# Final output tile of the last layer: its second-half projection, residual add, layer-norm statistics and store, split into smaller pieces

A Trainium2 kernel in raw Bass, reviewed for correctness before it was run.

## The reference

~~~python
import math
import jax, jax.numpy as jnp
from jax import lax
import numpy as np
D_MODEL = 1024
BATCH = 1
SEQ = 512
DEPTH = 2
DEC_BATCH = 1
DEC_SEQ = 64
PAST_LEN = 256
CHUNK = 64
Q_BLOCK = 128
H_A = 8
HD_A = 64
W_A = H_A * HD_A
H_B = 8
HD_B = 64
W_B = H_B * HD_B
H_IDX = 8
D_IDX = 64
MAX_SELECT = 256
N_BUCKETS = 32
MAX_DISTANCE = 128
LN_EPS = 1e-5
ALPHA = (2 * DEPTH) ** 0.25
BETA = (8 * DEPTH) ** -0.25
SB_SCALE = HD_A ** -0.5
ATT_SCALE = HD_B ** -0.5
SPLIT_SIZES = (W_A, W_A, W_A, W_A, W_B, HD_B, HD_B, W_B, H_IDX * D_IDX, D_IDX, H_IDX, D_MODEL, D_MODEL)
D_IN = 4 * W_A + 2 * W_B + 2 * HD_B + H_IDX * D_IDX + D_IDX + H_IDX + 2 * D_MODEL
kernel_name = 'stickbreak_dsa_hybrid_stream_step'
def layer_norm(x, g, b):
    xf = x.astype(jnp.float32)
    mu = jnp.mean(xf, axis=-1, keepdims=True)
    var = jnp.mean(jnp.square(xf - mu), axis=-1, keepdims=True)
    return ((xf - mu) * lax.rsqrt(var + LN_EPS) * g + b).astype(x.dtype)
def t5_bucket(rel):
    half = N_BUCKETS // 2
    max_exact = half // 2
    n = jnp.abs(rel)
    n_f = jnp.maximum(n, 1).astype(jnp.float32)
    large = max_exact + (jnp.log(n_f / max_exact) / math.log(MAX_DISTANCE / max_exact)
                         * (half - max_exact)).astype(jnp.int32)
    large = jnp.minimum(large, half - 1)
    return jnp.where(rel > 0, half, 0) + jnp.where(n < max_exact, n, large)
def stick_breaking(q, k, v, q_pos, k_pos):
    z = jnp.einsum('bthd,bshd->bhts', q, k).astype(jnp.float32) * SB_SCALE
    before = k_pos[None, :] < q_pos[:, None]
    log_keep = jnp.where(before, jax.nn.log_sigmoid(-z), 0.0)
    later = lax.cumsum(log_keep, axis=3, reverse=True) - log_keep
    a = jnp.where(before, jnp.exp(jax.nn.log_sigmoid(z) + later), 0.0)
    return jnp.einsum('bhts,bshd->bthd', a.astype(v.dtype), v)
def sparse_attention(q, k, v, q_idx, w_idx, k_idx, q_pos, k_pos, rel_bias, n_select):
    admissible = (k_pos[None, :] // CHUNK) <= (q_pos[:, None] // CHUNK)
    head_scores = jax.nn.relu(jnp.einsum('bthi,bsi->bths', q_idx, k_idx).astype(jnp.float32))
    index_score = jnp.einsum('bth,bths->bts', w_idx.astype(jnp.float32), head_scores)
    index_score = jnp.where(admissible[None], index_score, -jnp.inf)
    _, sel = lax.top_k(index_score, n_select)
    sel_pos = k_pos[sel]
    valid = (sel_pos // CHUNK) <= (q_pos[None, :, None] // CHUNK)
    gather = jax.vmap(lambda rows, idx: rows[idx])
    k_sel = gather(k, sel)
    v_sel = gather(v, sel)
    logits = jnp.einsum('bthd,btkd->bhtk', q, k_sel).astype(jnp.float32) * ATT_SCALE
    bias = rel_bias[t5_bucket(sel_pos - q_pos[None, :, None])]
    logits = logits + jnp.moveaxis(bias, 3, 1).astype(jnp.float32)
    logits = jnp.where(valid[:, None], logits, -jnp.inf)
    p = jax.nn.softmax(logits, axis=-1)
    return jnp.einsum('bhtk,btkd->bthd', p.astype(v.dtype), v_sel)
def _to_blocks(a):
    b, t = a.shape[:2]
    return jnp.moveaxis(a.reshape(b, t // Q_BLOCK, Q_BLOCK, *a.shape[2:]), 1, 0)
def _from_blocks(a):
    a = jnp.moveaxis(a, 0, 1)
    return a.reshape(a.shape[0], a.shape[1] * a.shape[2], *a.shape[3:])
def _blockwise(fn, q_arrays, q_pos):
    xs = tuple(_to_blocks(a) for a in q_arrays) + (q_pos.reshape(-1, Q_BLOCK),)
    return _from_blocks(lax.map(lambda args: fn(*args), xs))
def _split_points():
    return [int(c) for c in np.cumsum(SPLIT_SIZES)[:-1]]
def trunk_layer(x, past, q_pos, k_pos, blocked, n_select, w_in, b_in, w_pa, w_pb, w_out, ln_g, ln_b, rel_bias):
    b, t, _ = x.shape
    proj = x @ w_in + b_in
    (q_a, k_a, v_a, g_a, q_b, k_b, v_b, g_b, q_i, k_i, w_i, r_a, r_b) = jnp.split(proj, _split_points(), axis=-1)
    q_a = q_a.reshape(b, t, H_A, HD_A)
    k_a = k_a.reshape(b, t, H_A, HD_A)
    v_a = v_a.reshape(b, t, H_A, HD_A)
    q_b = q_b.reshape(b, t, H_B, HD_B)
    q_i = q_i.reshape(b, t, H_IDX, D_IDX)
    new_rows = (k_a, v_a, k_b, v_b, k_i)
    if past is not None:
        k_a, v_a, k_b, v_b, k_i = (jnp.concatenate([p, n], axis=1) for p, n in zip(past, new_rows))
    if blocked:
        y_a = _blockwise(lambda qa, qp: stick_breaking(qa, k_a, v_a, qp, k_pos), (q_a,), q_pos)
        y_b = _blockwise(lambda qb, qi, wi, qp: sparse_attention(qb, k_b, v_b, qi, wi, k_i, qp, k_pos, rel_bias, n_select),
                         (q_b, q_i, w_i), q_pos)
    else:
        y_a = stick_breaking(q_a, k_a, v_a, q_pos, k_pos)
        y_b = sparse_attention(q_b, k_b, v_b, q_i, w_i, k_i, q_pos, k_pos, rel_bias, n_select)
    y_a = y_a.reshape(b, t, W_A) * jax.nn.silu(g_a)
    y_b = y_b.reshape(b, t, W_B) * jax.nn.silu(g_b)
    merged = jax.nn.sigmoid(r_a) * (y_a @ w_pa) + jax.nn.sigmoid(r_b) * (y_b @ w_pb)
    x = layer_norm(ALPHA * x + merged @ w_out, ln_g, ln_b)
    return x, new_rows
def setup_inputs(seed: int = 0) -> dict:
    key = jax.random.key(seed)
    ks = jax.random.split(key, 18)
    nrm = jax.random.normal
    f32 = jnp.float32
    col_scale = jnp.concatenate([jnp.full((n,), s, f32) for n, s in zip(
        SPLIT_SIZES, (1.0, 1.0, BETA, 1.0, 1.0, 1.0, BETA, 1.0, 1.0, 1.0, 1.0, 1.0, 1.0))])
    return {
        'x_prompt': nrm(ks[0], (BATCH, SEQ, D_MODEL), f32),
        'x_sample': nrm(ks[1], (DEC_BATCH, DEC_SEQ, D_MODEL), f32),
        'cache_sb_k': nrm(ks[2], (DEPTH, DEC_BATCH, PAST_LEN, H_A, HD_A), f32),
        'cache_sb_v': BETA * nrm(ks[3], (DEPTH, DEC_BATCH, PAST_LEN, H_A, HD_A), f32),
        'cache_dsa_k': nrm(ks[4], (DEPTH, DEC_BATCH, PAST_LEN, HD_B), f32),
        'cache_dsa_v': BETA * nrm(ks[5], (DEPTH, DEC_BATCH, PAST_LEN, HD_B), f32),
        'cache_idx_k': nrm(ks[6], (DEPTH, DEC_BATCH, PAST_LEN, D_IDX), f32),
        'ln_in_g': 1.0 + 0.02 * nrm(ks[7], (D_MODEL,), f32),
        'ln_in_b': 0.02 * nrm(ks[8], (D_MODEL,), f32),
        'w_in': nrm(ks[9], (DEPTH, D_MODEL, D_IN), f32) * (D_MODEL ** -0.5) * col_scale,
        'b_in': 0.02 * nrm(ks[10], (DEPTH, D_IN), f32),
        'w_proj_a': nrm(ks[11], (DEPTH, W_A, D_MODEL), f32) * (W_A ** -0.5),
        'w_proj_b': nrm(ks[12], (DEPTH, W_B, D_MODEL), f32) * (W_B ** -0.5),
        'w_out': nrm(ks[13], (DEPTH, D_MODEL, D_MODEL), f32) * (D_MODEL ** -0.5) * BETA,
        'ln_g': 1.0 + 0.02 * nrm(ks[14], (DEPTH, D_MODEL), f32),
        'ln_b': 0.02 * nrm(ks[15], (DEPTH, D_MODEL), f32),
        'rel_bias': 0.2 * nrm(ks[16], (N_BUCKETS, H_B), f32),
    }
def reference(x_prompt, x_sample, cache_sb_k, cache_sb_v, cache_dsa_k, cache_dsa_v, cache_idx_k,
              ln_in_g, ln_in_b, w_in, b_in, w_proj_a, w_proj_b, w_out, ln_g, ln_b, rel_bias):
    seq = x_prompt.shape[1]
    dec_seq = x_sample.shape[1]
    past_len = cache_sb_k.shape[2]
    pos_prompt = jnp.arange(seq, dtype=jnp.int32)
    pos_keys_s = jnp.arange(past_len + dec_seq, dtype=jnp.int32)
    pos_query_s = pos_keys_s[past_len:]
    n_sel_prompt = min(MAX_SELECT, seq // 4)
    n_sel_sample = min(MAX_SELECT, (past_len + dec_seq) // 4)
    hp = layer_norm(x_prompt, ln_in_g, ln_in_b)
    hs = layer_norm(x_sample, ln_in_g, ln_in_b)
    rows_p, rows_s = [], []
    for layer in range(DEPTH):
        weights = (w_in[layer], b_in[layer], w_proj_a[layer], w_proj_b[layer], w_out[layer],
                   ln_g[layer], ln_b[layer], rel_bias)
        hp, new_p = trunk_layer(hp, None, pos_prompt, pos_prompt, True, n_sel_prompt, *weights)
        past = (cache_sb_k[layer], cache_sb_v[layer], cache_dsa_k[layer], cache_dsa_v[layer], cache_idx_k[layer])
        hs, new_s = trunk_layer(hs, past, pos_query_s, pos_keys_s, False, n_sel_sample, *weights)
        rows_p.append(new_p)
        rows_s.append(new_s)
    new_sb_k_p, new_sb_v_p, new_dsa_k_p, new_dsa_v_p, new_idx_k_p = (jnp.stack(r) for r in zip(*rows_p))
    new_sb_k_s, new_sb_v_s, new_dsa_k_s, new_dsa_v_s, new_idx_k_s = (jnp.stack(r) for r in zip(*rows_s))
    return (hp, hs, new_sb_k_p, new_sb_v_p, new_dsa_k_p, new_dsa_v_p, new_idx_k_p,
            new_sb_k_s, new_sb_v_s, new_dsa_k_s, new_dsa_v_s, new_idx_k_s)
_drawn_inputs = setup_inputs
def setup_inputs(seed=0):
    import zlib
    import numpy as np
    out = dict(_drawn_inputs(seed))
    spreads = {}
    factors = {'cache_sb_k': 8.0,
     'cache_sb_v': 8.0,
     'cache_dsa_k': 5.506,
     'cache_dsa_v': 4.447,
     'cache_idx_k': 4.958,
     'ln_in_g': 2.79,
     'ln_in_b': 2.923,
     'w_proj_b': 3.886,
     'rel_bias': 8.0}
    for name, (base, spread) in spreads.items():
        noise = np.random.default_rng([zlib.crc32(name.encode()), seed]).standard_normal(out[name].shape)
        drawn = base * np.exp(spread * noise) if base else spread * noise
        out[name] = __import__('jax').numpy.asarray(drawn.astype(out[name].dtype))
    for name, factor in factors.items():
        out[name] = (out[name] * factor).astype(out[name].dtype)
    return out
~~~

## The kernel before

This version passed the check below.

Parts that the change does not touch are left out, as marked.

~~~python
import numpy as np
import concourse.bass as bass
from concourse import mybir
from contextlib import ExitStack
D = 1024
DEPTH = 2
SEQ = 512
DEC = 64
PAST = 256
TOK = DEC + SEQ
KEYS = PAST + TOK
NH = 8
HD = 64
W = NH * HD
D_IN = 4 * W + 2 * W + 2 * HD + W + HD + NH + 2 * D
CHUNK = 64
ALPHA = (2 * DEPTH) ** 0.25
LN_EPS = 1e-5
SCALE = HD ** -0.5
N_BUCKETS = 32
MAX_DISTANCE = 128
K8 = D // 128
HALF = TOK // 2
PAIRS = NH // 2
NEG = -1.0e30
SP_CLAMP = 40.0
TAKEN = -3.4e38
BARRED = -3.3e38
TAKEN_BELOW = -3.35e38
SEL_PROMPT = min(256, SEQ // 4)
SEL_SAMPLE = min(256, (PAST + DEC) // 4)
REL = 384
C_QA, C_KA, C_VA, C_GA = 0, W, 2 * W, 3 * W
C_QB = 4 * W
C_KB = C_QB + W
C_GB = C_KB + 2 * HD
C_QI = C_GB + W
C_KI = C_QI + W
C_RA = C_KI + HD + NH
C_RB = C_RA + D
UNITS = ([("KI", 0)] + [("QI", m) for m in range(4)] + [("KV", 0)]
# ... lines 42 to 44 left out
NU = len(UNITS)
U = {x: n for n, x in enumerate(UNITS)}
N_WO = U[("WO", 0)]
N_G = U[("GB", 0)]
N_QA = U[("QA", 0)]
CHUNKS = ([("KI", 0, 1), ("QI", 0, 2), ("QI", 1, 2), ("KV", 0, 1)]
# ... lines 51 to 53 left out
NC = len(CHUNKS)
assert NC % 2 == 0 and NU % 2 == 0
FIRST_UNIT = [sum(c[2] for c in CHUNKS[:n]) for n in range(NC + 1)]
DMAS = [2 if c[0] == "PR" else 1 for c in CHUNKS]
SLOT_DMAS = [sum(DMAS[n] for n in range(s, NC, 2)) for s in range(2)]
CHUNK_OF = [n for n, c in enumerate(CHUNKS) for _ in range(c[2])]
# ... lines 60 to 63 left out
GROUP = []
for _k, _m in UNITS[:T0]:
    GROUP.append(GROUP[-1] + (2 if UNITS[len(GROUP) - 1][0] == "PR" else 1) if GROUP else 0)
NG = GROUP[-1] + 2
assert NG % 2 == 0
SUMS = ("A21+A22", "S1-A11", "A12-S2", "A11-A21")
ST_LEFT = ("A11", "S2", "A12", "S1", "S4", "S3", "A22")
ST_BANK = (0, 1, 0, 2, 3, 4, 5)
QUARTERS = []
# ... lines 73 to 75 left out
Q_WO = len(QUARTERS)
QUARTERS += [("WO", q, i) for q in range(4) for i in range(2)]
NQ = len(QUARTERS)
N_USED = NQ - 2
QAT = {x: n for n, x in enumerate(QUARTERS)}
N_PAIR = 2 * (4 - J0)
PR_BANK = (0, 4)
# ... lines 83 to 86 left out
BANK_USES = []
# ... lines 88 to 90 left out
BANK_AT = {x: n for n, x in enumerate(BANK_USES)}
# ... lines 92 to 100 left out
N_EV = act_evacs(N_WO)
def norm_order(L):
    return (4, 0, 1, 2, 3) if L == DEPTH else (0, 1, 2, 3, 4)
BIAS_COL = {"QA": 0, "KA": 4, "VA": 8, "GA": 12, "QB": 16, "KV": 20, "GB": 21, "QI": 25, "KI": 29, "RA": 30, "RB": 38}
NBIAS = 46
TILES = [(128 * i, 128) for i in range(4)] + [(SEQ, DEC)]
QI_AT = 128
FIRST_PAIR = 256
PROMPT_I = [3, 2, 1]
IDX = [("p", i) for i in PROMPT_I] + [("s", 0)]
N_IDX = len(IDX)
BT_ORDER = IDX + [("p", 0)]
N_B = len(BT_ORDER) * NH
NBP = N_B // 2
P_SLOTS = 6
QA_GROUPS = [(n, ks) for n in range(8)
             for ks in (((0, 1, 2, 3), (4, 5, 6, 7)) if n in (0, 7) else ((0, 1, 2), (3, 4, 5), (6, 7)))]
QA_HALF_AT = {p: n for p, (n, ks) in enumerate(QA_GROUPS) if ks[-1] == 7}
# ... lines 119 to 123 left out
N_SC = 320 + 256 + 384 + 512
N_MASK = 320 + 128 + 256 + 384 + 512
TR = [("KV", 0)] + [("KA", m) for m in range(4)] + [("VA", m) for m in range(4)]
TR_AFTER = {U[x] + (2 if x[0] == "KV" else 1): j for j, x in enumerate(TR)}
N_TR = len(TR)
RELUS = 5
A_CHUNKS = 3
NP = PAIRS * A_CHUNKS
A_LAG = 3
A_UNITS = 8
Y_ORDER = [4, 5, 6, 7, 0, 1, 2, 3]
A_TILES = ([(3, 0, 512)], [(2, 0, 384), (0, 384, 128)], [(1, 0, 256)])
A_WIDTH = (1024, 1024, 832)
A_ROWS = ([(0, 512), (512, 512)], [(0, 384), (384, 128), (512, 384), (896, 128)],
          [(0, 256), (256, 256), (512, PAST + DEC)])
HALVES_AT = {p: [p - 1] for p in range(A_LAG - 1, NP)} | {NP: [11, 12], NP + 1: [13, 14], NP + 2: [15]}
A_MASK_AT = (0, 128, 256)
S_HALF = (PAST + DEC) // 2
SUMS_AT = {11: (0,), 12: (1, 2, 3), 13: (4,), 14: (5, 6, 7)}
SS_KEYS = (128, 128, DEC)
def build(nc, A, outs):
    f32, f32r, bf16 = mybir.dt.float32, mybir.dt.float32r, mybir.dt.bfloat16
    ALU, ACT, AX = mybir.AluOpType, mybir.ActivationFunctionType, mybir.AxisListType
    (y_prompt, y_sample, sbk_p, sbv_p, dk_p, dv_p, ik_p, sbk_s, sbv_s, dk_s, dv_s, ik_s) = outs
    x_kept = nc.dram_tensor("x_kept", [128, 5 * D], f32, kind="Internal").ap()
    rel_rows_one = nc.dram_tensor("rel_bias_rows_one", [NH, REL], f32, kind="Internal").ap()
    scratch = nc.dram_tensor("rel_bias_rows", [128, NH, REL], f32, kind="Internal").ap()
    ctx = ExitStack()
    with ctx:
        def sb(name, shape, dt):
            return ctx.enter_context(nc.sbuf_tensor(name, shape, dt))
        def sem(name):
            return ctx.enter_context(nc.semaphore(name))
        with nc.sbuf_tensor("t1_hi", [128, 4, HALF], f32r) as t1_hi, nc.sbuf_tensor("t1_lo", [128, 4, HALF], f32r) as t1_lo, \
                nc.sbuf_tensor("t3_hi", [128, 4, HALF], f32r) as t3_hi, nc.sbuf_tensor("t4_lo", [128, 4, HALF], f32r) as t4_lo:
            pass
        with nc.sbuf_tensor("q_hi", [128, 4, TOK], f32r) as q_hi, nc.sbuf_tensor("q_lo", [128, 4, TOK], f32r) as q_lo:
# ... lines 161 to 168 left out
        with nc.sbuf_tensor("w_sums", [128, 4, 4, 128], f32) as w_sums:
            pass
        with nc.sbuf_tensor("first_sums", [128, 2, 4, 128], f32), nc.sbuf_tensor("t24", [128, 4, HALF], f32) as t24:
# ... lines 172 to 176 left out
        before_s = sb("before_s", [128, PAST + DEC], bf16)
        bias_all = sb("bias_all", [128, DEPTH * NBIAS], f32)
        bias = sb("bias", [128, NBIAS], f32)
        bias_q = sb("bias_q", [128, 8], f32)
        with nc.sbuf_tensor("t1", [128, 4, HALF], f32) as t1:
            pass
        with nc.sbuf_tensor("t2_lo", [128, 4, HALF], f32r) as t2_lo:
            pass
        ki_nat = sb("ki_nat", [128, 5, HD + NH], f32)
        kv_nat = sb("kv_nat", [128, 7, 128], f32)
        with nc.sbuf_tensor("t3_lo", [128, 4, HALF], f32r) as t3_lo:
            pass
        stage = sb("stage", [128, 2, 640], f32)
        top8 = sb("top8", [128, 2, 8], f32)
        row_min = sb("row_min", [128, P_SLOTS], f32)
        row_sum = sb("row_sum", [128, P_SLOTS], f32)
        row_inv = sb("row_inv", [128, P_SLOTS], f32)
        stats = sb("stats", [128, 5, 12], f32)
        mean_var = sb("mean_var", [128, 5, 2], f32)
        std = sb("std", [128, 5], f32)
        rstd = sb("rstd", [128, 5], f32)
        spare = sb("spare", [128, 1], f32)
        gb_T = sb("gb_T", [128, 16], f32)
        one_eps = sb("one_eps", [128, 3], f32)
        REGION = 19712
        with nc.sbuf_tensor("attn", [128, REGION], f32) as attn:
            pass
        with ExitStack() as layout:
            layout.enter_context(nc.sbuf_tensor("below_keys", [128, PAIRS * SEQ + PAIRS * 2 * DEC + PAIRS * KEYS + 7 * W], f32))
            kb_hi, kb_lo, ki_hi, ki_lo = (layout.enter_context(nc.sbuf_tensor(n, [128, KEYS], f32r))
                                          for n in ("kb_hi", "kb_lo", "ki_hi", "ki_lo"))
        with ExitStack() as layout:
            wo_hi = layout.enter_context(nc.sbuf_tensor("wo_hi", [128, 4, 1024], f32r))
            wo_lo = layout.enter_context(nc.sbuf_tensor("wo_lo", [128, 4, 1024], f32r))
# ... lines 211 to 261 left out
        ps = ctx.enter_context(nc.psum_tensor("ps", [128, 8, 512], f32))
# ... lines 263 to 348 left out
        s_mul = sem("merge_step")
        s_mhi = sem("merged_hi_ready")
        s_mlo = sem("merged_lo_ready")
        s_qhi_w = sem("weight_quarter_hi_ready")
        s_qlo_w = sem("weight_quarter_lo_ready")
        s_qdone = sem("weight_quarter_used")
        s_whi = sem("second_w_out_hi_ready")
        s_wlo = sem("second_w_out_lo_ready")
        s_wsum = sem("weight_sums_ready")
        s_tf = sem("token_sum_steps")
        s_th = sem("token_sum_hi_ready")
        s_st = sem("block_products_combined")
        s_c11 = sem("first_block_out_of_psum")
        s_wo = sem("w_out_tile_done")
        s_res = sem("residual_added")
        s_res_hi = sem("sample_residual_high_parts_added")
        s_bnst = sem("bn_stats_ready")
        s_mv = sem("mean_var_ready")
        s_std = sem("std_ready")
        s_spare = sem("sqrt_table_loaded")
        s_rstd = sem("rstd_ready")
        s_scaled = sem("x_times_g")
        s_x0 = sem("x_first_half_ready")
        s_x = sem("x_second_half_ready")
        s_out = sem("outputs_stored")
        s_kv_st = sem("kv_stored")
        s_ki_st = sem("ki_stored")
        s_ka_st = [sem(f"ka_stored{s}") for s in range(2)]
        s_va_st = sem("va_stored")
        block = ctx.enter_context(nc.Block())
        def w_chunk(c, L):
# ... lines 380 to 382 left out
            if kind == "PR":
                return [(k8[:, 4 * i:4 * i + 4, :],
                         w[slice(L, L + 1), :, 256 * n:256 * n + 256].rearrange("o (k p) c -> p (o k) c", p=128))
                        for i, w in enumerate((A["w_proj_a"], A["w_proj_b"]))]
            if kind == "WO":
                rows_in = slice(512 * (n % 2), 512 * (n % 2) + 512)
                return [(slot[:, :].rearrange("p (k c) -> p k c", k=4),
                         A["w_out"][slice(L, L + 1), rows_in, 512 * (n // 2):512 * (n // 2) + 512]
# ... lines 391 to 451 left out
        def _(sp):
            for t in range(4):
                sp.dma_start(x_nat[:, t, :], A["x_prompt"][0, 128 * t:128 * t + 128]).then_inc(s_xin[t], 16)
            sp.dma_start(x_nat[0:DEC, 4, :], A["x_sample"][0]).then_inc(s_xin[4], 16)
            def weights(c, L):
                if c < 2:
# ... lines 458 to 479 left out
            for L in range(DEPTH):
                for c in range(NC):
# ... lines 482 to 492 left out
                        sp.wait_ge(s_qlo_w, L * NQ)
                        sp.dma_start(bias_near[:, :, :],
                                     bass.AP(scratch.tensor, 127, [[NH * REL - 1, 128], [REL, NH], [1, 256]])).then_inc(s_bn, 16)
                    if c == 2:
                        sp.wait_ge(s_x0, L * 5 + 5)
                        sp.wait_ge(s_x, L * 5 + 5)
                        sp.dma_start(x_kept, x_nat[:, :, :].rearrange("p a n -> p (a n)")).then_inc(s_kept, 16)
                    if CHUNKS[c][0:2] == ("WO", 0):
                        sp.wait_ge(s_qdone, L * N_USED + QAT[("PR", 6, 0)])
                        sp.wait_ge(s_gate, L * 8 + 8)
                        sp.wait_ge(s_kept, L * 16 + 16)
                        sp.dma_start(x_nat[:, :, :].rearrange("p a n -> p (a n)"), x_kept).then_inc(s_back, 16)
            for p, t in enumerate(norm_order(DEPTH)):
                t0, n = TILES[t]
                sp.wait_ge(s_x0, DEPTH * 5 + p + 1)
                sp.wait_ge(s_x, DEPTH * 5 + p + 1)
                sp.dma_start(y_prompt[0, t0:t0 + n] if t < 4 else y_sample[0],
                             x_nat[0:n, t, :]).then_inc(s_out, 16)
            sp.wait_ge(s_out, 80)
        @block.tensor
        def _(pe):
            mm = nc.tensor.matmul
            pe.wait_ge(s_ident, 16)
            pe.wait_ge(s_gbr, 32)
            nc.tensor.transpose(ps[:, 0, 0:16], gb_rows[0:16, :], ident[0:16, 0:16]).then_inc(s_gbt, 1)
            nb = DEPTH * NBIAS
            def keep_warm(times):
                for n in range(times):
                    nc.tensor.transpose(ps[:, 3, 128 * (n % 4):128 * (n % 4) + 128], ident, ident)
            def first_transposes(pair):
                for t in (2 * pair, 2 * pair + 1):
                    keep_warm(6)
                    for b in range(4):
                        i = 4 * pair + b
                        if b % 2 == 0:
                            pe.wait_ge((s_x0, s_x)[b // 2], t + 1)
                        if pair and t % 2 == 0:
                            pe.wait_ge(s_xf, i - 3)
                        for k in (2 * b, 2 * b + 1):
                            at = 256 * (k % 2) + 128 * (t % 2)
                            last = nc.tensor.transpose(ps[:, 4 + b, at:at + 128], x_nat[:, t, 128 * k:128 * k + 128], ident)
                        if t % 2:
                            last.then_inc(s_xt, 1)
# ... lines 536 to 540 left out
            def x_transpose(L, t):
                t0, n = TILES[t]
                for kk in range(2):
                    i = 2 * t + kk
                    pe.wait_ge((s_x0, s_x)[kk], L * 5 + t + 1)
                    if i >= 4:
                        pe.wait_ge(s_xlo if L else s_xf, L * 10 + i - 3)
                    elif L:
                        pe.wait_ge(s_res, (L - 1) * 10 + i + 1)
                    for k in range(4):
                        f = 128 * (4 * kk + k)
# ... lines 552 to 554 left out
            for L in range(DEPTH):
# ... lines 556 to 597 left out
                def front(u, half):
# ... lines 599 to 603 left out
                    if L:
                        pe.wait_ge(s_res, L * 10 - (2 if u == 0 else 0))
                    _, hi, lo = unit_views(u)
                    rows_out = HD + NH if UNITS[u][0] == "KI" else 128
# ... lines 608 to 624 left out
                if L == 0:
                    pe.wait_ge(s_bias, 64 * DEPTH)
                    nc.tensor.transpose(ps[:, 3, 0:nb], bias_rows[0:nb, :], ident[0:nb, 0:nb]).then_inc(s_biasT, 1)
                front(0, 1)
# ... lines 629 to 895 left out
                ST_RIGHT = ((xT_hi[:, first, left], xT_lo[:, first, left]), (t2_hi[:, :, :], t2_lo[:, :, :]),
# ... lines 897 to 920 left out
                        quarter_product(QAT[(kind, J, i)], ps[:, tail_bank(kind, J, ST_BANK[i]), 0:HALF], ST_RIGHT[i],
                                        i == 2).then_inc(s_qdone, 1)
                def merge_products(m):
                    for i in range(2):
                        for half in range(2):
                            cols = slice(HALF * half, HALF * half + HALF)
                            bank_free("PR", m, 2 * i + half)
                            last = quarter_product(QAT[("PR", m, i)], ps[:, tail_bank("PR", m, 2 * i + half), 0:HALF],
                                                   (late_y_hi[:, 4 * i:4 * i + 4, cols], late_y_lo[:, 4 * i:4 * i + 4, cols]))
                        last.then_inc(s_qdone, 1)
                for J in range(J0, 4):
                    pair_products("RA", J)
                    pair_products("RB", J)
                    merge_products(2 * J)
                    merge_products(2 * J + 1)
                def out_products(u, t, bank, first, last_k):
                    t0, nt = TILES[t]
                    _, hi, lo = unit_views(u)
                    q = (u - N_WO) % 4
                    if t == 4:
                        for k in range(2):
                            both = late_m_both[:, 2 * q + k, :]
                            for i, b in enumerate((hi, lo)):
                                last = mm(ps[:, bank, :], both, b[:, k, :],
                                          start=(first and k == 0 and i == 0), stop=(last_k and k == 1 and i == 1),
                                          skip_group_check=True)
                            if u < N_WO + 3:
                                last.then_inc(s_qdone, 1)
                        return last
                    for k in range(2):
                        for i, (a, b) in enumerate(((late_m_hi, hi), (late_m_hi, lo), (late_m_lo, hi))):
                            last = mm(ps[0:nt, bank, :], a[:, 2 * q + k, t0:t0 + nt], b[:, k, :],
                                      start=(first and k == 0 and i == 0), stop=(last_k and k == 1 and i == 2),
                                      skip_group_check=True)
                    return last
                for q in range(4):
                    pe.wait_ge(s_qlo_w, L * NQ + Q_WO + 2 * q + 2)
                    pe.wait_ge(s_mlo, L * 8 + 2 * q + 2)
                    for t in range(5):
                        if q == 0 and t % 2 == 0:
                            pe.wait_ge(s_mul, L * 16 + 13 + t // 2)
                        last = out_products(N_WO + q, t, (4, 5, 6, 7, 0)[t], q == 0, q == 3)
                        if q == 3:
                            last.then_inc(s_wo, 1)
                for p, t in enumerate(norm_order(L + 1)):
                    if p < 2:
                        pe.wait_ge(s_mul, L * 16 + 16)
                    elif p >= 3:
                        pe.wait_ge(s_res, L * 10 + 3 + p)
                    for q in range(4):
                        if p == 0:
                            pe.wait_ge(s_wlo, L * 4 + q + 1)
                        last = out_products(N_WO + 4 + q, t, (1, 2, 3, 1, 2)[p], q == 0, q == 3)
                    last.then_inc(s_wo, 1)
                    if p >= 1 and L + 1 < DEPTH:
                        x_transpose(L + 1, p - 1)
        @block.scalar
        def _(act):
            act_f = nc.scalar.activation
            def head_of(L, u):
                c = CHUNK_OF[u]
                if u == FIRST_UNIT[c]:
                    act.wait_ge(s_arr[c % 2], L * 16 * SLOT_DMAS[c % 2] + 16 * arrived_at(c))
                if u < 2:
                    if L:
                        act.wait_ge(s_wo, L * 10 - 5)
                elif u < T0:
                    act.wait_ge(s_grp, L * NG + groups_through(u - 2))
# ... lines 989 to 1009 left out
            def first_stds(tiles):
                for t in tiles:
                    act.wait_ge(s_mv, t + 1)
                    act_f(std[:, t:t + 1], mean_var[:, t, 1:2], ACT.Sqrt, bias=one_eps[:, 1:2]).then_inc(s_std, 1)
            def first_norm_front():
                first_stds((0, 1))
# ... lines 1016 to 1037 left out
            def norm_front(L):
                for t in range(6):
                    if t < 5:
                        act.wait_ge(s_mv, L * 5 + t + 1)
                        i = norm_order(L)[t]
                        act_f(std[:, i:i + 1], mean_var[:, i, 1:2], ACT.Sqrt, bias=one_eps[:, 1:2]).then_inc(s_std, 1)
                    if L == DEPTH:
                        continue
# ... lines 1046 to 1065 left out
            act.wait_ge(s_biasT, 1)
            act_f(bias_all[:, :], ps[:, 3, 0:DEPTH * NBIAS], ACT.Copy).then_inc(s_biasall, 1)
            act.wait_ge(s_biasall, 1)
            for L in range(DEPTH):
# ... lines 1070 to 1308 left out
                def pair_sigmoids(kind, J, next_quarters):
                    P = pair_of(kind, J)
# ... lines 1311 to 1366 left out
                for Q in range(Q_WO + 4, NQ):
                    quarter_head(Q)
                for u in range(N_WO + 4, NU):
                    head(u)
                norm_front(L + 1)
        @block.vector
        def _(dve):
            v = nc.vector
            v.memset(one_eps[:, 0:1], 1.0).then_inc(s_const_b, 1)
            v.memset(one_eps[:, 1:2], LN_EPS).then_inc(s_const_b, 1)
            v.memset(one_eps[:, 2:3], -SP_CLAMP).then_inc(s_const_b, 1)
            v.memset(bias_rows[:, :], 0.0).then_inc(s_biasz, 1)
            v.memset(x_nat[DEC:128, 4, :], 0.0).then_inc(s_const_b, 1)
            def layer_norm(L, p):
                done = L * 5
                t = norm_order(L)[p]
                dve.wait_ge(s_bnst, L * 10 + 5 + p + 1)
                v.bn_aggr(mean_var[:, t, :], stats[:, t, :]).then_inc(s_mv, 1)
                dve.wait_ge(s_mv, done + p + 1)
                row = x_nat[:, t, :]
                v.scalar_tensor_tensor(row, row, mean_var[:, t, 0:1], gb[:, 0, :], ALU.subtract,
                                       ALU.mult).then_inc(s_scaled, 1)
                dve.wait_ge(s_std, done + p + 1)
                v.reciprocal(rstd[:, t:t + 1], std[:, t:t + 1]).then_inc(s_rstd, 1)
                dve.wait_ge(s_rstd, done + p + 1)
                dve.wait_ge(s_scaled, done - 5 + p + 1)
                for half, signal in ((slice(0, 512), s_x0), (slice(512, D), s_x)):
                    v.scalar_tensor_tensor(x_nat[:, t, half], x_nat[:, t, half], rstd[:, t:t + 1], gb[:, 1, half],
                                           ALU.mult, ALU.add).then_inc(signal, 1)
            def x_rest(L, t):
                t0, n = TILES[t]
                for kk in range(2):
                    i = 2 * t + kk
                    dve.wait_ge(s_xhi, L * 10 + i + 1)
                    hi = xT_hi[:, 4 * kk:4 * kk + 4, t0:t0 + n].bitcast(f32)
                    v.tensor_tensor(xT_lo[:, 4 * kk:4 * kk + 4, t0:t0 + n],
                                    ps[:, 4 + i % 4, 0:4 * n].rearrange("p (k n) -> p k n", k=4), hi,
                                    ALU.subtract).then_inc(s_xlo, 1)
            def first_stats(t):
                dve.wait_ge(s_xin[t], 16)
                for n in range(2):
                    v.bn_stats(stats[:, t, 6 * n:6 * n + 6], x_nat[:, t, 512 * n:512 * n + 512]).then_inc(s_bnst, 1)
                dve.wait_ge(s_bnst, 2 * t + 2)
                v.bn_aggr(mean_var[:, t, :], stats[:, t, :]).then_inc(s_mv, 1)
            def first_norm(t):
                dve.wait_ge(s_std, t + 1)
                v.reciprocal(rstd[:, t:t + 1], std[:, t:t + 1]).then_inc(s_rstd, 1)
                dve.wait_ge(s_rstd, t + 1)
                for half, signal in ((slice(0, 512), s_x0), (slice(512, D), s_x)):
                    v.tensor_scalar(x_nat[:, t, half], x_nat[:, t, half], mean_var[:, t, 0:1], rstd[:, t:t + 1],
                                    ALU.subtract, ALU.mult).then_inc(signal, 1)
            def first_x_rest(i):
                dve.wait_ge(s_xhi, i + 1)
# ... lines 1420 to 1464 left out
            for L in range(DEPTH):
                if L == 0:
# ... lines 1467 to 1470 left out
                    for n in range(2):
                        v.tensor_copy(before[:, 384 + 128 * n:512 + 128 * n], before_f).then_inc(s_const_b, 1)
                        r = slice(64 * n, 64 * n + 64)
                        v.tensor_copy(before_s[r, PAST:PAST + DEC], before_f[r, r]).then_inc(s_const_b, 1)
                    v.tensor_scalar(mask[:, 320:448], admit_f, -1.0, None, ALU.mult).then_inc(s_const_b, 1)
                    dve.wait_ge(s_const_b, 11)
                def query_lo(u):
# ... lines 1478 to 1499 left out
                N_TOP = 2 * (3 * (SEL_PROMPT // 8) + SEL_SAMPLE // 8) + 3
                def accumulate(ti):
# ... lines 1502 to 1504 left out
                    for h in range(NH):
# ... lines 1506 to 1508 left out
                        if h == 0:
                            v.tensor_scalar(acc, relu[0:n, s % RELUS, 0:nk], w, None, ALU.mult).then_inc(s_acc, 1)
                        else:
                            dve.wait_ge(s_acc, L * NH * N_IDX + s)
                            v.scalar_tensor_tensor(acc, relu[0:n, s % RELUS, 0:nk], w, acc, ALU.mult,
                                                   ALU.add).then_inc(s_acc, 1)
                for ti in range(N_IDX):
                    accumulate(ti)
# ... lines 1517 to 1524 left out
                for ti, (kind, i) in enumerate(IDX):
# ... lines 1526 to 1538 left out
                    v.tensor_scalar(mask[0:n, mk:mk + nk], acc, TAKEN_BELOW, -NEG, ALU.is_gt,
                                    ALU.mult).then_inc(s_mask, 1)
                assert n_top == N_TOP
                def masked_logits(s):
# ... lines 1543 to 1553 left out
                def normalise(p):
# ... lines 1555 to 1562 left out
                    for hh in range(2):
                        x = prob[0:n, c + hh, 0:nk]
                        v.tensor_scalar(x, x, row_inv[0:n, c + hh:c + hh + 1], None, ALU.mult).then_inc(s_pn, 1)
                def yb_out(r):
                    ti, m = divmod(2 * r, PAIRS)
# ... lines 1568 to 1571 left out
                def qa_half(n):
# ... lines 1573 to 1576 left out
                    if n % 2 == 0:
                        dve.wait_ge(s_qh, L * PAIRS + m + 1)
                        v.tensor_scalar(q_a[:, m, 0:HALF], ps[:, 7, 0:HALF], SCALE, bias_q[:, m:m + 1], ALU.mult,
                                        ALU.add).then_inc(s_qhev, 1)
                    else:
                        dve.wait_ge(s_grp, L * NG + groups_through(N_QA + m))
# ... lines 1583 to 1586 left out
                        v.tensor_scalar(q_a[:, m, HALF:SEQ], ps[:, 7, 0:SEQ - HALF], SCALE, bias_q[:, m:m + 1],
                                        ALU.mult, ALU.add).then_inc(s_ev, 1)
                def for_both(a):
                    return bass.AP(a.tensor, a.offset, [list(a.ap[0]), [0, 2], list(a.ap[1])])
                late_s = before_s[:, :].rearrange("p (a k) -> p a k", a=2)
                def mask_z(p):
# ... lines 1593 to 1608 left out
                    v.scalar_tensor_tensor(both(sp_slot[p % 3]), ps[:, 0:2, 0:n], SP_CLAMP, late, ALU.min,
                                           ALU.add).then_inc(s_min, 1)
                    if p >= 3:
                        dve.wait_ge(s_at, L * NP + p - 2)
                    if c == 2:
                        v.tensor_tensor(sample(x), ps[:, 0:2, 256:256 + S_HALF], late_s, ALU.add)
                    v.tensor_tensor(both(x), ps[:, 0:2, 0:n], late, ALU.add).then_inc(s_zm, 1)
                def sum_later(p):
                    dve.wait_ge(s_ln, L * NP + p + 1)
# ... lines 1618 to 1624 left out
                def gate_half(n):
# ... lines 1626 to 1635 left out
                    v.tensor_scalar(gate[:, i, HALF * (n % 2):HALF * (n % 2) + HALF], ps[:, 4 + n % 2, 0:HALF],
                                    bias[:, col:col + 1], None, ALU.add).then_inc(s_gh, 1)
                def ya_out(m):
                    dve.wait_ge(s_av, L * NP + A_CHUNKS * m + A_CHUNKS)
# ... lines 1640 to 1683 left out
                def weight_sums(kind, J, steps):
                    P = pair_of(kind, J)
# ... lines 1686 to 1689 left out
                    if 0 in steps:
                        dve.wait_ge(s_arr[c % 2], L * 16 * SLOT_DMAS[c % 2] + 16 * arrived_at(c))
                        if P:
                            dve.wait_ge(s_qlo_w, L * NQ + quarter_of_pair(P - 1) + 4)
                        v.tensor_tensor(s1, a21, a22, ALU.add).then_inc(s_wsum, 1)
                        dve.wait_ge(s_wsum, done + 1)
                        v.tensor_tensor(s2, s1, a11, ALU.subtract).then_inc(s_wsum, 1)
# ... lines 1697 to 1704 left out
                def combine(kind, J, steps):
                    P = pair_of(kind, J)
# ... lines 1707 to 1712 left out
                    if 0 in steps:
# ... lines 1714 to 1722 left out
                        dve.wait_ge(s_st, at + 1)
                        v.tensor_tensor(acc, acc, bank(1), ALU.add).then_inc(s_st, 1)
                    if 1 in steps:
                        dve.wait_ge(s_qdone, q0 + 4)
                        dve.wait_ge(s_st, at + 2)
                        v.tensor_tensor(c12, acc, bank(3), ALU.add).then_inc(s_st, 1)
                        dve.wait_ge(s_qdone, q0 + 5)
                        dve.wait_ge(s_st, at + 3)
                        v.tensor_tensor(c12, c12, bank(4), ALU.add).then_inc(s_st, 1)
                    if 2 in steps:
                        dve.wait_ge(s_qdone, q0 + 6)
                        v.tensor_tensor(acc, acc, bank(5), ALU.add).then_inc(s_st, 1)
                        dve.wait_ge(s_st, at + 5)
                        v.tensor_tensor(c22, acc, bank(3), ALU.add).then_inc(s_st, 1)
                        dve.wait_ge(s_qdone, q0 + 7)
                        v.tensor_tensor(acc, acc, bank(6), ALU.add).then_inc(s_st, 1)
                for r in range(NBP // 2):
                    if 2 * r - 1 in QA_HALF_AT:
# ... lines 1741 to 1777 left out
                for n, i in enumerate(Y_ORDER):
                    dve.wait_ge(s_silu, L * A_UNITS + n + 1)
                    y = qy[:, y_row(i), :]
                    v.tensor_tensor(y, y, gate[:, i, :], ALU.mult).then_inc(s_gate, 1)
                def y_rest(n):
                    i = Y_ORDER[n]
# ... lines 1784 to 1786 left out
                def scale_and_shift_x():
                    dve.wait_ge(s_back, 16)
                    dve.wait_ge(s_gb_in, 32)
                    for t in range(5):
                        row = x_nat[:, t, :]
                        v.tensor_tensor(row, row, gain_in, ALU.mult).then_inc(s_x_in, 1)
                    for t in range(5):
                        row = x_nat[:, t, :]
                        dve.wait_ge(s_x_in, t + 1)
                        v.tensor_tensor(row, row, shift_in, ALU.add).then_inc(s_x_in, 1)
                    dve.wait_ge(s_x_in, 10)
                def merge(m, steps=(0, 1, 2)):
                    u = U[("PR", m)]
                    a, b = qy[:, sig_slot("RA", m), :], qy[:, sig_slot("RB", m), :]
                    for i in steps:
                        if i == 2:
                            dve.wait_ge(s_mul, L * 16 + 2 * m + 2)
                            v.tensor_tensor(a, a, b, ALU.add).then_inc(s_pr, 1)
                            return
                        if i == 0:
# ... lines 1807 to 1813 left out
                        sg = (a, b)[i].rearrange("p (a n) -> p a n", a=2)
                        v.tensor_tensor(sg, sg, ps[:, bank:bank + 2, 0:HALF], ALU.mult).then_inc(s_mul, 1)
                def merged_lo(m):
                    dve.wait_ge(s_mhi, L * 8 + m + 1)
# ... lines 1818 to 1865 left out
                dve.wait_ge(s_back, L * 16 + 16)
                def residual(j, p):
                    t = norm_order(L + 1)[p] if j else p
                    nt = TILES[t][1]
                    n = 5 * j + p
                    dve.wait_ge(s_wo, L * 10 + n + 1)
                    xs = x_nat[0:nt, t, 512 * j:512 * j + 512]
                    bank = ((4, 5, 6, 7, 0), (1, 2, 3, 1, 2))[j][p]
                    if t < 4:
                        v.scalar_tensor_tensor(xs, xs, ALPHA, ps[:, bank, :], ALU.mult, ALU.add).then_inc(s_res, 1)
                    else:
                        v.scalar_tensor_tensor(xs, xs, ALPHA, ps[0:nt, bank, :], ALU.mult,
                                               ALU.add).then_inc(s_res_hi, 1)
                        dve.wait_ge(s_res_hi, L * 2 + j + 1)
                        v.tensor_tensor(xs, xs, ps[nt:2 * nt, bank, :], ALU.add).then_inc(s_res, 1)
                    dve.wait_ge(s_res, L * 10 + n + 1)
                    v.bn_stats(stats[:, t, 6 * j:6 * j + 6], x_nat[:, t, 512 * j:512 * j + 512]).then_inc(s_bnst, 1)
                for t in range(5):
                    residual(0, t)
                dve.wait_ge(s_gb, L * 32 + 32)
                for t in range(6):
                    if t < 5:
                        residual(1, t)
                        layer_norm(L + 1, t)
                    if t >= 1 and L + 1 < DEPTH:
                        x_rest(L + 1, t - 1)
        @block.gpsimd
        def _(pool):
            g = nc.gpsimd
            pool.sem_inc(s_lo, 1)
            for L in range(DEPTH):
                def rest(u):
                    pool.wait_ge(s_hi, L * T0 + u + 1)
                    src, hi, lo = unit_views(u)
                    half = lo.shape[1] // 2
                    g.tensor_tensor(lo[:, 0:half, :], src[:, 0:half, :], hi[:, 0:half, :].bitcast(f32), ALU.subtract)
                    g.tensor_tensor(lo[:, half:, :], src[:, half:, :], hi[:, half:, :].bitcast(f32),
                                    ALU.subtract).then_inc(s_lo, 1)
# ... lines 1904 to 1907 left out
                if L:
                    pool.wait_ge(s_wo, L * 10)
                LS = slice(L, L + 1)
                for dst, src in ((past_i, A["cache_idx_k"]), (past_b, A["cache_dsa_k"])):
# ... lines 1912 to 1948 left out
                def masked_bias(s):
# ... lines 1950 to 1962 left out
                    if h < 2 and far:
                        g.tensor_copy(mb[:, 0:far], mask[0:n, mk:mk + far])
                    g.tensor_tensor(mb[:, far:nk], mask[0:n, mk + far:mk + nk], bn, ALU.add).then_inc(s_mb, 1)
                for u in range(4, N_QA + 2):
                    if u == N_QA:
# ... lines 1968 to 2029 left out
                for u in range(N_WO + 4, NU):
                    pool.wait_ge(s_whi, L * 4 + u - N_WO - 3)
                    src, hi, lo = unit_views(u)
                    g.tensor_tensor(lo[:, 0, :], src[:, 0, :], hi[:, 0, :].bitcast(f32), ALU.subtract)
                    g.tensor_tensor(lo[:, 1, :], src[:, 1, :], hi[:, 1, :].bitcast(f32), ALU.subtract).then_inc(s_wlo, 1)
            pool.wait_ge(s_ki_st, DEPTH * 32)
            pool.wait_ge(s_kv_st, DEPTH * 64)
            for s in range(2):
                pool.wait_ge(s_ka_st[s], DEPTH * 64)
            pool.wait_ge(s_va_st, DEPTH * 32)
def constants():
    c = np.zeros((128, 4, 128), np.float32)
# ... lines 2042 to 2056 left out
INS = ["x_prompt", "x_sample", "cache_sb_k", "cache_sb_v", "cache_dsa_k", "cache_dsa_v", "cache_idx_k",
       "ln_in_g", "ln_in_b", "w_in", "b_in", "w_proj_a", "w_proj_b", "w_out", "ln_g", "ln_b", "rel_bias"]
OUTS = [(1, SEQ, D), (1, DEC, D),
        (DEPTH, 1, SEQ, NH, HD), (DEPTH, 1, SEQ, NH, HD), (DEPTH, 1, SEQ, HD), (DEPTH, 1, SEQ, HD), (DEPTH, 1, SEQ, HD),
        (DEPTH, 1, DEC, NH, HD), (DEPTH, 1, DEC, NH, HD), (DEPTH, 1, DEC, HD), (DEPTH, 1, DEC, HD), (DEPTH, 1, DEC, HD)]
def kernel(**inputs):
# ... lines 2063 to 2067 left out
    for name, a in given.items():
        arrays[f"in_{name}"] = a
        A[name] = nc.dram_tensor(f"in_{name}", a.shape, mybir.dt.from_np(a.dtype), kind="ExternalInput").ap()
    outs = [nc.dram_tensor(f"out_{i}", s, mybir.dt.float32, kind="ExternalOutput").ap() for i, s in enumerate(OUTS)]
# ... lines 2072 to 2075 left out
~~~

## The change

The change shortens the tail after the last matmuls of the kernel. For the last tile of the last layer, the second half of the w_out product is computed as two 256-column pieces in two PSUM banks. VectorE can then add the residual and take statistics on the left piece while TensorE still works on the right one. Statistics for that tile are gathered in four 256-wide groups and aggregated once. The tile's output is stored in two halves, so that the first store starts while the second half is still being scaled.

~~~diff
--- before.py
+++ after.py
@@ -191,8 +191,9 @@
         row_min = sb("row_min", [128, P_SLOTS], f32)
         row_sum = sb("row_sum", [128, P_SLOTS], f32)
         row_inv = sb("row_inv", [128, P_SLOTS], f32)
         stats = sb("stats", [128, 5, 12], f32)
+        end_stats = sb("end_stats", [128, 24], f32)
         mean_var = sb("mean_var", [128, 5, 2], f32)
         std = sb("std", [128, 5], f32)
         rstd = sb("rstd", [128, 5], f32)
         spare = sb("spare", [128, 1], f32)
@@ -360,8 +361,11 @@
         s_st = sem("block_products_combined")
         s_c11 = sem("first_block_out_of_psum")
         s_wo = sem("w_out_tile_done")
         s_res = sem("residual_added")
+        s_wo_left = sem("w_out_final_tile_left_done")
+        s_res_left = sem("residual_added_final_tile_left")
+        s_bn_left = sem("bn_stats_final_tile_left_ready")
         s_res_hi = sem("sample_residual_high_parts_added")
         s_bnst = sem("bn_stats_ready")
         s_mv = sem("mean_var_ready")
         s_std = sem("std_ready")
@@ -504,12 +508,17 @@
                         sp.dma_start(x_nat[:, :, :].rearrange("p a n -> p (a n)"), x_kept).then_inc(s_back, 16)
             for p, t in enumerate(norm_order(DEPTH)):
                 t0, n = TILES[t]
                 sp.wait_ge(s_x0, DEPTH * 5 + p + 1)
+                if p == 4:
+                    sp.dma_start(y_prompt[0, t0:t0 + n, 0:512], x_nat[0:n, t, 0:512]).then_inc(s_out, 16)
+                    sp.wait_ge(s_x, DEPTH * 5 + p + 1)
+                    sp.dma_start(y_prompt[0, t0:t0 + n, 512:D], x_nat[0:n, t, 512:D]).then_inc(s_out, 16)
+                    continue
                 sp.wait_ge(s_x, DEPTH * 5 + p + 1)
                 sp.dma_start(y_prompt[0, t0:t0 + n] if t < 4 else y_sample[0],
                              x_nat[0:n, t, :]).then_inc(s_out, 16)
-            sp.wait_ge(s_out, 80)
+            sp.wait_ge(s_out, 96)
         @block.tensor
         def _(pe):
             mm = nc.tensor.matmul
             pe.wait_ge(s_ident, 16)
@@ -932,9 +941,9 @@
                     pair_products("RA", J)
                     pair_products("RB", J)
                     merge_products(2 * J)
                     merge_products(2 * J + 1)
-                def out_products(u, t, bank, first, last_k):
+                def out_products(u, t, bank, first, last_k, cols=slice(0, 512)):
                     t0, nt = TILES[t]
                     _, hi, lo = unit_views(u)
                     q = (u - N_WO) % 4
                     if t == 4:
@@ -948,9 +957,9 @@
                                 last.then_inc(s_qdone, 1)
                         return last
                     for k in range(2):
                         for i, (a, b) in enumerate(((late_m_hi, hi), (late_m_hi, lo), (late_m_lo, hi))):
-                            last = mm(ps[0:nt, bank, :], a[:, 2 * q + k, t0:t0 + nt], b[:, k, :],
+                            last = mm(ps[0:nt, bank, cols], a[:, 2 * q + k, t0:t0 + nt], b[:, k, cols],
                                       start=(first and k == 0 and i == 0), stop=(last_k and k == 1 and i == 2),
                                       skip_group_check=True)
                     return last
                 for q in range(4):
@@ -966,8 +975,17 @@
                     if p < 2:
                         pe.wait_ge(s_mul, L * 16 + 16)
                     elif p >= 3:
                         pe.wait_ge(s_res, L * 10 + 3 + p)
+                    if p == 4 and L + 1 == DEPTH:
+                        for q in range(4):
+                            last = out_products(N_WO + 4 + q, t, 2, q == 0, q == 3, slice(0, 256))
+                        last.then_inc(s_wo_left, 1)
+                        pe.wait_ge(s_res, L * 10 + 8)
+                        for q in range(4):
+                            last = out_products(N_WO + 4 + q, t, 3, q == 0, q == 3, slice(256, 512))
+                        last.then_inc(s_wo, 1)
+                        continue
                     for q in range(4):
                         if p == 0:
                             pe.wait_ge(s_wlo, L * 4 + q + 1)
                         last = out_products(N_WO + 4 + q, t, (1, 2, 3, 1, 2)[p], q == 0, q == 3)
@@ -1380,9 +1398,13 @@
             def layer_norm(L, p):
                 done = L * 5
                 t = norm_order(L)[p]
                 dve.wait_ge(s_bnst, L * 10 + 5 + p + 1)
-                v.bn_aggr(mean_var[:, t, :], stats[:, t, :]).then_inc(s_mv, 1)
+                if L == DEPTH and p == 4:
+                    dve.wait_ge(s_bn_left, 3)
+                    v.bn_aggr(mean_var[:, t, :], end_stats[:, :]).then_inc(s_mv, 1)
+                else:
+                    v.bn_aggr(mean_var[:, t, :], stats[:, t, :]).then_inc(s_mv, 1)
                 dve.wait_ge(s_mv, done + p + 1)
                 row = x_nat[:, t, :]
                 v.scalar_tensor_tensor(row, row, mean_var[:, t, 0:1], gb[:, 0, :], ALU.subtract,
                                        ALU.mult).then_inc(s_scaled, 1)
@@ -1879,14 +1901,34 @@
                         dve.wait_ge(s_res_hi, L * 2 + j + 1)
                         v.tensor_tensor(xs, xs, ps[nt:2 * nt, bank, :], ALU.add).then_inc(s_res, 1)
                     dve.wait_ge(s_res, L * 10 + n + 1)
                     v.bn_stats(stats[:, t, 6 * j:6 * j + 6], x_nat[:, t, 512 * j:512 * j + 512]).then_inc(s_bnst, 1)
+                def final_stats(i):
+                    t = norm_order(DEPTH)[4]
+                    return v.bn_stats(end_stats[:, 6 * i:6 * i + 6], x_nat[:, t, 256 * i:256 * i + 256])
+                def final_residual():
+                    t = norm_order(DEPTH)[4]
+                    left, right = x_nat[:, t, 512:768], x_nat[:, t, 768:1024]
+                    dve.wait_ge(s_wo_left, 1)
+                    v.scalar_tensor_tensor(left, left, ALPHA, ps[:, 2, 0:256], ALU.mult, ALU.add).then_inc(s_res_left, 1)
+                    dve.wait_ge(s_res_left, 1)
+                    final_stats(2).then_inc(s_bn_left, 1)
+                    dve.wait_ge(s_wo, L * 10 + 10)
+                    v.scalar_tensor_tensor(right, right, ALPHA, ps[:, 3, 256:512], ALU.mult, ALU.add).then_inc(s_res, 1)
+                    dve.wait_ge(s_res, L * 10 + 10)
+                    final_stats(3).then_inc(s_bnst, 1)
                 for t in range(5):
                     residual(0, t)
+                if L + 1 == DEPTH:
+                    for i in range(2):
+                        final_stats(i).then_inc(s_bn_left, 1)
                 dve.wait_ge(s_gb, L * 32 + 32)
                 for t in range(6):
                     if t < 5:
-                        residual(1, t)
+                        if t == 4 and L + 1 == DEPTH:
+                            final_residual()
+                        else:
+                            residual(1, t)
                         layer_norm(L + 1, t)
                     if t >= 1 and L + 1 < DEPTH:
                         x_rest(L + 1, t - 1)
         @block.gpsimd
~~~

## The check

The check is the build for the chip, then a run in the instruction-level simulator with its race detector on. The run must end, and the outputs must be finite and agree with the reference within bounds. The ways it can end:

A. it passes
B. a data race: two accesses to the same memory (SBUF, PSUM or DRAM) that nothing orders, a PSUM bank conflict among them
C. a semaphore race: a wait that different increments can meet, or an increment or clear that is not ordered with a wait and can change what the wait sees
D. deadlock or hang: instructions wait on each other for ever, whether the build finds the cycle, the simulator stops, or the run times out
E. NaN or inf turns up in an output or on the way
F. wrong values: finite, but they differ from the reference by more than the check allows
G. a read of memory that was never written or still holds another tile's data, or an access out of bounds
H. the build refuses the kernel: no space, an operand or instruction that the hardware rules do not allow, or a check of the builder such as low-precision accumulation
I. the chip stops the program with an error

## The review, before the run

The special path runs only for `L + 1 == DEPTH` (L = 1) and p = 4. `norm_order(2)` is (4, 0, 1, 2, 3), so t = 3, with 128 rows and t0 = 384. The sample tile is p = 0, so the `t == 4` branch of `out_products`, which ignores `cols`, is never reached with a partial slice.

**PSUM banks.** The second-half banks are (1, 2, 3, 1, 2).
- The left piece goes to bank 2, last read by `residual(1, 1)`, whose increment makes `s_res` 17. The existing `pe.wait_ge(s_res, L * 10 + 3 + p)` is 17 at p = 4.
- The right piece goes to bank 3, last read by `residual(1, 2)`, which makes `s_res` 18. The new `pe.wait_ge(s_res, L * 10 + 8)` is 18.
- While VectorE reads `ps[:, 2, 0:256]`, TensorE writes bank 3 only. While the left piece is written, VectorE can be reading bank 3 or 1, never 2.
- Each piece has its own start matmul (`first and k == 0 and i == 0`). The Trainium skill's PSUM page says a start clears the written-bits of the whole bank over the quadrants it writes. With the pieces in separate banks, neither disturbs the other.

**TensorE to VectorE.** `s_wo_left` gets one increment, on the last left matmul, and VectorE waits for 1. `s_wo` still gets one increment per p, the last on the right piece, so `dve.wait_ge(s_wo, L * 10 + 10)` waits for 20 of 20. TensorE's waits for 17 and 18 depend on residuals that precede `final_residual` on VectorE and need only products p = 1 and 2. There is no cycle.

**Column mapping.** Units `N_WO + 4 + q` hold output columns 512 to 1023. PSUM columns 0:256 meet `x_nat[:, t, 512:768]`, and 256:512 meet 768:1024. The weight slice uses the same `cols`. This is correct.

**Statistics.** `end_stats` has four groups of six.
- Groups 0 and 1 read columns 0:512 of tile 3. `residual(0, 3)` wrote them and waited on `s_res` before its own `bn_stats`.
- Group 2 follows `dve.wait_ge(s_res_left, 1)`. Group 3 follows `s_res` at 20.
- Groups 0, 1 and 2 make `s_bn_left` 3; group 3 makes `s_bnst` 30.
- `layer_norm(2, 4)` waits for `s_bnst` at 20 + 5 + 5 = 30 and for `s_bn_left` at 3, so every group is complete before `bn_aggr`. The VectorE page warns that program order alone does not protect a same-engine read after a write; every such pair here has a wait.
- The groups have equal counts, so the aggregate equals the old mean and variance up to rounding.
- `stats[:, 3, 0:6]` is still written with its `s_bnst` increment, so the count does not shift. It is simply not read in the last norm.

**Norm and later waits.** `s_mv`, `s_std`, `s_scaled`, `s_x0` and `s_x` keep one increment per tile. ScalarE's `norm_front` needs no change. `bn_aggr` precedes the in-place scaling of the row, and the `s_bnst` wait closes the last statistics read.

**Stores.** The first-half DMA reads `x_nat[0:n, t, 0:512]` after `s_x0` reaches 15. VectorE may then still be writing 512:1024, which are disjoint bytes. The second half waits for `s_x` at 15. Four whole stores and two half stores give 6 × 16 = 96, matching `sp.wait_ge(s_out, 96)`.

**Layout.** `end_stats` adds 96 bytes per partition after `stats`. The nearest earlier overlay, `t3_lo`, takes 4608 bytes and fits inside `stage` (5120 bytes), so the shifted small tensors stay clear of it. `attn` and its overlays move together. Three more semaphores are added.

**Least trust.** SBUF capacity deserves the least trust: the 77 KiB `attn` region sits above `end_stats`, and the excerpt does not show how much space is left. An extra 96 bytes is unlikely to matter. The 24-wide `bn_aggr` is new as well, but it is a plain multiple of the six-value group already used.

Chances: A 91%, B 2%, C 1%, D 1%, E 0.5%, F 1.5%, G 0.5%, H 2%, I 0.5%.

Forecast: A

## The result

The version passed the check. It also gave the right result on a Trainium2 chip.

## Which parts matter

Each of these was run through the same check:

- the change without its part at lines 970 to 1384 (from `for q in range(4):`) of the kernel before: deadlocked ("DeadlockException: Deadlock detected! / simulate(): machine quiescent with 13 timeline(s) still parked — deadlock: /   core 0 I-10059: parked on SemWait { wait: SyncWait { sync_type: semaphore, id: 211, ant_name: Some("mean_var_ready"), wait_mode: sem_ge_imm, wait_value: Some(15), wait_reg: None }, receive_overhead_ns: 8 }")
- the change without its part at lines 1883 to 1888 (from `for t in range(5):`) of the kernel before: deadlocked ("DeadlockException: Deadlock detected! / simulate(): machine quiescent with 9 timeline(s) still parked — deadlock: /   core 0 I-10084: parked on SemWait { wait: SyncWait { sync_type: semaphore, id: 211, ant_name: Some("mean_var_ready"), wait_mode: sem_ge_imm, wait_value: Some(15), wait_reg: None }, receive_overhead_ns: 8 }")

## Why

The split path runs once: L = 1, p = 4, tile t = 3. It holds because each new read comes after a wait on the write it reads and each reused bank has a wait for its last reader.

**Banks.** The second-half products use banks 1, 2, 3, 1, 2. In layer 1 the first-half residuals bring `s_res` to 15, so `residual(1, 1)`, the reader of bank 2, makes it 17, and `residual(1, 2)`, the reader of bank 3, makes it 18. The left piece goes to bank 2 behind `pe.wait_ge(s_res, L * 10 + 3 + p)`, which is 17. The right piece goes to bank 3 behind `pe.wait_ge(s_res, L * 10 + 8)`, which is 18. Had the second wait been left out, TensorE could have written bank 3 while VectorE still read it for p = 2. Had both pieces stayed in bank 2, TensorE could have written the right columns while VectorE read the left ones. The Trainium skill's page on PSUM says different columns do not help there: a collision goes by bank and quadrant. Neither slip was run.

**Hand-over of the pieces.** On TensorE the left group ends with `last.then_inc(s_wo_left, 1)` and the right group with the usual `s_wo` increment, the twentieth. On VectorE `final_residual` waits for `s_wo_left` at 1 and then for `s_wo` at 20. The first run with a part left out took away the TensorE split together with the new `bn_aggr` branch. Nothing then raised `s_wo_left`. VectorE reaches `dve.wait_ge(s_wo_left, 1)` before its last `layer_norm`, so it stops there and the fifteenth `s_mv` increment never comes. ScalarE's `norm_front(2)` waits for that count, which fits the printed wait on `mean_var_ready` at 15.

**Statistics.** Groups 0 and 1 and the left piece raise `s_bn_left` to 3; the right piece makes `s_bnst` 30. `layer_norm(2, 4)` waits for both before `bn_aggr` reads `end_stats`. The second run left out the `final_stats` and `final_residual` code, so VectorE used `residual(1, 4)`. That call waits for `s_wo` at 20, which TensorE still gives, and it raises `s_res` and `s_bnst` as before. The next stop in code order is `dve.wait_ge(s_bn_left, 3)`, which nothing raises, and it stands before the `bn_aggr` that would make `s_mv` 15. The same wait is printed. By code order that version also reads bank 2 columns 256:512 in `residual(1, 4)`, where the right piece no longer lands, but the run stopped before any output showed it.

**Columns and stores.** PSUM and weight slices share `cols`, and columns 0:256 and 256:512 meet `x_nat` columns 512:768 and 768:1024. A swap would have given wrong values (not run). Four whole stores and two half stores make 6 × 16 = 96, matching `sp.wait_ge(s_out, 96)`. Each half store waits for the signal of its own half.

The two runs show that neither of the two parts can be left out while the rest of the change stays. They do not test the bank-3 wait, the choice of banks, the group boundaries or the split store one by one. Whether the tail got shorter is not shown.

## On a chip

The version also gave the right result on a Trainium2 chip, so the result did not rest on the simulator alone. The Trainium skill's PSUM page says a bank collision raises an error status and can corrupt reads on silicon; the waits in the code keep TensorE and VectorE in different banks here. The number of chip runs is not shown, nor is any timing.

## The review in hindsight

The forecast was right. The deciding step was the count of bank readers: "which makes `s_res` 18. The new `pe.wait_ge(s_res, L * 10 + 8)` is 18", together with the count of `s_bn_left` to 3 and `s_bnst` to 30. The review's pairing of `s_wo_left` and `s_bn_left` with their waits matches both deadlocked runs: each removed the only increments that a remaining wait needed.

The place named for least trust, SBUF capacity, was settled by the build: the extra 96 bytes per partition fit. No real flaw in the reasoning shows.

## What to carry to other kernels

When one step is split into pieces with signals of their own, count every new semaphore on both sides: in both runs the code that raises a new semaphore was left out, a remaining wait for it could not be met and the kernel deadlocked. The wait a deadlock report prints may lie downstream of the cause, so walk back to the first unmet wait in code order. When a piece moves to another PSUM bank, find that bank's last reader and wait for its count, because engines must be kept apart by bank and quadrant, not by column.
